# A change to a kernel

A Trainium2 kernel in Tile. Each change is traced through the code before it is run; then its result is given, and at the end why.

## The inputs

From the reference program:

~~~python
D_MODEL = 1024
BATCH = 1
SEQ = 512
DEPTH = 2
N_A_LAYERS = DEPTH // 2
N_B_LAYERS = DEPTH - N_A_LAYERS
N_DENSE_FFN = (DEPTH + 1) // 2
N_MOE_FFN = DEPTH // 2
S5_GROUP = 16
S5_GROUPS = D_MODEL // S5_GROUP
S5_STATE = 64
S5_DT_MIN = 1e-3
S5_DT_MAX = 1e-1
MLA_HEADS = 8
QK_NOPE = 128
QK_ROPE = 64
V_DIM = 128
Q_LORA = 256
KV_LORA = 128
ROPE_THETA = 10000.0
Q_BLOCK = 128
FFN_DIM = 2816
N_EXPERTS = 8
TOP_K = 2
EXPERT_DIM = 3584
ROUTE_BLOCK = 128
ALPHA = (2.0 * DEPTH) ** 0.25
BETA = (8.0 * DEPTH) ** -0.25
LN_EPS = 1e-5
RMS_EPS = 1e-6
kernel_name = 'yoco_s5_mla_moe_deepnorm'
~~~

The reference program's inputs, by name, type and shape:

~~~text
x: float32 [1, 512, 1024]
s5_lam_re: float32 [1, 64, 64]
s5_lam_im: float32 [1, 64, 64]
s5_log_step: float32 [1, 64]
s5_b_re: float32 [1, 64, 64, 16]
s5_b_im: float32 [1, 64, 64, 16]
s5_c_re: float32 [1, 64, 16, 64]
s5_c_im: float32 [1, 64, 16, 64]
s5_d: float32 [1, 1024]
s5_w_glu: float32 [1, 1024, 2048]
mla_q_w_a: float32 [1, 1024, 256]
mla_q_norm: float32 [1, 256]
mla_q_w_b: float32 [1, 256, 1536]
mla_o_w: float32 [1, 1024, 1024]
kv_w_a: float32 [1024, 192]
kv_norm: float32 [128]
kv_w_b: float32 [128, 2048]
ffn_w_in: float32 [1, 1024, 5632]
ffn_w_out: float32 [1, 2816, 1024]
moe_router: float32 [1, 1024, 8]
moe_w_in: float32 [1, 8, 1024, 7168]
moe_w_out: float32 [1, 8, 3584, 1024]
ln_g: float32 [2, 2, 1024]
ln_b: float32 [2, 2, 1024]
~~~

## The kernel

This version passes the check below. Parts that the changes do not touch are left out, as marked.

~~~python
import math
from contextlib import ExitStack
import concourse.bass as bass
import concourse.tile as tile
from concourse import mybir
F = mybir.dt.float32
R = mybir.dt.float32r
H = mybir.dt.float16
I32 = mybir.dt.int32
AF = mybir.ActivationFunctionType
OP = mybir.AluOpType
AX = mybir.AxisListType
D = 1024
KD = 8
SEQ = 512
TT = 4
G, NP, GC = 64, 64, 16
L = 8
NJ = SEQ // L
# ... lines 20 to 22 left out
NE = 8
# ... lines 24 to 39 left out
WS = 1024.0
XS = 16.0
HS = 16.0
GS = 16384.0
LNS = 608
# ... lines 45 to 51 stand in the diff
        self.t = [a, b]
    def __getitem__(self, key):
        k = key[1]
        if isinstance(k, slice):
            return self.t[k.start // 4][(key[0], slice(k.start % 4, k.start % 4 + k.stop - k.start)) + key[2:]]
        return self.t[k // 4][(key[0], k % 4) + key[2:]]
class Stream:
# ... lines 59 to 62 left out
    def load(self, upto, alloc=None):
        while self.loaded < min(upto, len(self.chunks)):
            i = self.loaded
            dst = alloc() if alloc else self.k.big.tile([128, 2048], F, name="raw", tag="r8", bufs=6)
            for ap, lo, hi, view in self.chunks[i]:
                d = dst[:, lo:hi]
                self.k.nc.sync.dma_start(view(d) if view else d, ap)
# ... lines 70 to 100 left out
class Kernel:
    def __init__(self, tc, A, out, dev=None):
        self.tc, self.nc, self.A, self.out = tc, tc.nc, A, out
        self.dev = dev or {}
        self.pools = []
        self.nps = 8
    def pool(self, name, side, **kw):
        p = self.tc.alloc_tile_pool(name=name, bufs=1, side=side, **kw)
        self.pools.append(p)
        return p
    def close(self):
        for p in reversed(self.pools):
            if not p._released:
                p.release()
# ... lines 115 to 130 left out
        self.before = p.tile([128, 128], H, name="before")
        nc.vector.tensor_scalar(self.before, jp, 0.0, None, op0=OP.is_gt)
# ... lines 133 to 157 left out
    def load_gb(self, layer, which, eng=None):
        g = self.gbp.tile([128, 2, D], F, name="gb", tag="gb", bufs=1)
        for i, n in enumerate(("ln_g", "ln_b")):
            src = self.A[n][layer, which]
            (eng or self.nc.gpsimd).dma_start(g[:, i], bass.AP(tensor=src.tensor, offset=src.offset, ap=[[0, 128], [1, D]]))
        self.gb = g
        self.junk = self.gbp.tile([128, D], mybir.dt.bfloat16, name="junk", tag="junk", bufs=1)
    def ln(self, x, sums, t=None, by=1.0):
        V = self.nc.vector
        m = self.ln_sq(x, sums)
        if t is not None:
# ... lines 169 to 171 left out
        if t is None:
            self.ln_norm([m], by)
        else:
            r, = self.rsqrt([m[2]], 1.0 / D, 1e-5 * by * by)
        yield
        if t is None:
# ... lines 178 to 181 left out
    def ln_sq(self, x, sums):
        nc = self.nc
        V = nc.vector
        nm = self.small([128, 1], "ln_nm")
        if sums.shape[1] == 2:
            V.tensor_scalar(nm, sums[:, 0:1], sums[:, 1:2], -1.0 / D, op0=OP.add, op1=OP.mult)
        else:
            V.tensor_reduce(nm, sums, axis=AX.X, op=OP.add)
            V.tensor_scalar(nm, nm, -1.0 / D, None, op0=OP.mult)
        ss = self.small([128, 1], "ln_ss")
        nc.scalar.activation(self.junk, x, AF.Square, bias=nm, accum_out=ss)
        return x, nm, ss
    def ln_norm(self, ms, by=1.0):
        nc = self.nc
        rs = self.rsqrt([ss for _, _, ss in ms], 1.0 / D, 1e-5 * by * by)
        nbs = [self.small([128, 1], "ln_nb") for _ in ms]
        for (x, nm, ss), r, nb in zip(ms, rs, nbs):
            nc.vector.tensor_mul(nb, nm, r)
        for (x, nm, ss), r, nb in zip(ms, rs, nbs):
            nc.scalar.activation(x, x, AF.Identity, scale=r, bias=nb)
    def ln_gb(self, x, cut=LNS):
        nc = self.nc
        g, b = self.gb[:x.shape[0], 0], self.gb[:x.shape[0], 1]
        for eng, c in ((nc.vector, slice(0, cut)), (nc.gpsimd, slice(cut, D)))[cut == 0:]:
            eng.tensor_mul(x[:, c], x[:, c], g[:, c])
            eng.tensor_add(x[:, c], x[:, c], b[:, c])
    def bank(self, name="ps"):
        return self.ps.tile([128, 512], F, name=name, tag="ps", bufs=self.nps)
    def transpose_tt(self, src, tt):
        nc = self.nc
        for hf in range(2):
            p = self.bank()
            for i in range(4):
                k = hf * 4 + i
                nc.tensor.transpose(p[:, i * 128:(i + 1) * 128], src[:, k * 128:(k + 1) * 128], self.ident)
# ... lines 217 to 222 left out
        for _ in range(n):
            self.nc.tensor.matmul(p, self.identr, self.identr[:, None].to_broadcast([128, 4, 128]), start=True, stop=True)
    def mm3(self, out, lh, ll, rh, rl, first, last, **kw):
        mm = self.nc.tensor.matmul
        mm(out, lh, rh, start=first, stop=False, **kw)
# ... lines 228 to 237 stand in the diff
            k = 2 * kp + j
            o = k % 4 * 512
            self.mm3(acc, self.xh[:, k, ts], self.xl[:, k, ts], w[0][:, o:o + 512], w[1][:, o:o + 512], k == 0, k == KD - 1)
    def glu_quarter(self, q, st, before=None):
        acc = [self.bank("glu") for _ in range(TT)]
        for kp in range(4):
            if kp % 2 == 0:
                w = st.get(2 * q + kp // 2, not before)
            if before:
                before(kp)
            for tt in range(TT):
                self.glu_mms(acc[tt], tt, kp, w)
                if kp == 3:
                    self.glu_evac(q, tt, acc[tt])
    def glu_last(self, st):
# ... lines 253 to 256 left out
        def mms(tt):
            acc[tt] = self.bank("glu")
            for kp in range(4):
                self.glu_mms(acc[tt], tt, kp, ws[kp // 2])
        def evac(tt):
            self.glu_evac(3, tt, acc.pop(tt))
            ln[tt] = self.ln(self.X[:, tt], self.lsum[:, tt],
                             room[:, tt % 2 * D:(tt % 2 + 1) * D] if tt in GLU_FAST else None)
# ... lines 265 to 276 left out
        do = {"M": mms, "E": evac, "s": lambda tt: next(ln[tt]), "T": lambda tt: self.transpose_tt(self.X[:, tt], tt),
              "c": conv, "a": half(0), "b": half(256)}
        for f, i in GLU_ORDER.split():
# ... lines 280 to 287 left out
    def ffn_chunks(self):
        w = self.A["ffn_w_in"][0].rearrange("(k p) (v f) -> p k v f", p=128, v=2)
        c = []
        for f in range(NF):
            c.append([(w[:, :, v, f * 128:(f + 1) * 128], v * 1024, (v + 1) * 1024,
                       lambda d: d.rearrange("p (k f) -> p k f", k=KD)) for v in range(2)])
        w = self.A["ffn_w_out"][0].rearrange("(f p) d -> p f d", p=128)
        for f in range(0, NF, 2):
            c.append([(w[:, f:f + 2], 0, 2048, lambda d: d.rearrange("p (f d) -> p f d", f=2))])
# ... lines 297 to 300 left out
    def ffn_f(self, f, w, t0, t1):
# ... lines 302 to 305 left out
        for v, p in enumerate((pg, pu)):
# ... lines 307 to 345 left out
    def out_mms(self, acc, a, tt, w, first, last):
        ts = slice(tt * 128, (tt + 1) * 128)
        for k in range(2):
            for hf in range(2):
                s = slice(k * D + hf * 512, k * D + (hf + 1) * 512)
                self.mm3(acc[hf], a[0][:, k, ts], a[1][:, k, ts], w[0][:, s], w[1][:, s], first and k == 0, last and k == 1)
    def residual(self, tt, acc, t=None):
        sums = self.small([128, 2], "res_s")
# ... lines 354 to 358 left out
    def mla_chunks(self):
# ... lines 360 to 362 left out
        for kk in range(2):
            c.append([(wk[:, 4 * kk:4 * kk + 4], 0, 768, lambda d: d.rearrange("p (k n) -> p k n", k=4)),
                      (wq[:, 4 * kk:4 * kk + 4], 768, 1792, lambda d: d.rearrange("p (k n) -> p k n", k=4))])
        wb = self.A["mla_q_w_b"][0].rearrange("(k p) (h n) -> p k h n", p=128, n=192)
        c.append([(wb[:, k, :, 128:192], k * 512, (k + 1) * 512, lambda d: d.rearrange("p (h n) -> p h n", n=64))
# ... lines 368 to 394 left out
    def mla_a(self, tt, wa):
# ... lines 396 to 414 left out
        k2 = kr[:, 0]
# ... lines 416 to 458 left out
    def mla_rope_t(self, tt):
        nc = self.nc
        ts = slice(tt * 128, (tt + 1) * 128)
        for hf in range(2):
            pt = self.ps.tile([128, 512], H, name="ps", tag="ps", bufs=8)
# ... lines 464 to 492 left out
    def mla_scores(self, h, qb, qk):
# ... lines 494 to 497 left out
        mm = nc.tensor.matmul
# ... lines 499 to 504 left out
    def mla_soft(self, qb, p):
        nc = self.nc
        n = (qb + 1) * 128
        nm = self.small([128, 1], "sm_m")
# ... lines 509 to 536 left out
    def mla_pv(self, h):
# ... lines 538 to 542 left out
        mm = nc.tensor.matmul
        mm(p, vh[:, 0, hs], ph[:, 0], start=True, stop=False)
        for kb in range(1, 4):
            s = slice(kb * 128, 512)
            self.mm3(p[:, s], vh[:, kb, hs], vl[:, kb, hs], ph[:, kb, s], pl[:, kb, s], False, False,
                     skip_group_check=True)
# ... lines 549 to 551 left out
    def mla(self, st):
# ... lines 553 to 613 left out
        pt = self.slot("pt", low=True)
        self.pt = [pt[:, :2048], pt[:, 2048:]]
# ... lines 616 to 621 left out
        part = {}
# ... lines 623 to 737 left out
    def route(self, lg):
# ... lines 739 to 748 left out
        s3 = [128, TT, NE]
# ... lines 750 to 774 left out
        pp = self.bank()
# ... lines 776 to 794 left out
        self.pr = p.tile([128, TT, NE], F, name="pr")
# ... lines 796 to 798 left out
        V.tensor_reduce(self.pr, t4, axis=AX.X, op=OP.add)
# ... lines 800 to 802 left out
        def late():
# ... lines 804 to 822 left out
            self.at = p.tile([128, 2 * NE], I32, name="at")
# ... lines 824 to 877 left out
    def where(self, r):
# ... lines 879 to 886 left out
        for s0 in range(0, cap, 128):
            n = min(128, cap - s0)
            ps = self.gbank()
# ... lines 890 to 915 left out
        for part, x in enumerate((self.xfh, self.xfl)):
# ... lines 917 to 990 left out
    def moe_out(self, i):
# ... lines 992 to 999 left out
        for ft in range(2):
# ... lines 1001 to 1007 left out
            for dt in range(KD):
                b, o = divmod(dt, 3)
                s = slice(ft * D + dt * 128, ft * D + (dt + 1) * 128)
                self.mm3(y[:, b, o * cap:(o + 1) * cap], woh[:, s], wol[:, s], hh, hl, first and o == 0, last,
                         skip_group_check=True)
# ... lines 1013 to 1037 left out
        for s0 in range(0, cap, 128):
# ... lines 1039 to 1050 left out
    def moe_sum(self):
# ... lines 1052 to 1062 left out
        sums, nm, ss, nb, sc = (self.hp.tile([128, TT], F, name="sum_" + n) for n in "abcde")
        self.sums = ss
# ... lines 1065 to 1090 left out
        for step in STEPS:
# ... lines 1092 to 1094 left out
    def moe(self, late):
# ... lines 1096 to 1103 left out
        for part in range(3):
# ... lines 1105 to 1115 left out
        at = [0] * len(PLAN)
        rows = []
# ... lines 1118 to 1135 left out
        for i in range(tot + 1):
# ... lines 1137 to 1153 left out
            if i > 0:
                self.moe_out(i - 1)
                r, c = MOE[i - 1]
                if c == NCH - 1 and r != LAST:
                    self.moe_y(r)
                    if r in self.ys:
                        rows.append(self.moe_rows(r))
                    if r == RANKS[0]:
                        rows += [self.where(q) for q in RANKS[1:]]
        for w in [rows] + work:
            for g in w:
                list(g)
    def finish(self):
# ... lines 1167 to 1174 left out
        sums = self.small([128, 2], "res_s")[:cap]
# ... lines 1176 to 1184 left out
        nc.gpsimd.indirect_dma_start(out=self.out.rearrange("b s d -> (b s) d"),
                                     out_offset=bass.IndirectOffsetOnAxis(ap=self.at[:cap, 2 * LAST:2 * LAST + 1], axis=0), in_=v, in_offset=None)
# ... lines 1187 to 1194 left out
        ps = self.gbank()
        nc.tensor.matmul(ps[:, :TT + 2], self.ones, bad, start=True, stop=True)
        nb = p.tile([128, 1], F, name="nb")
        V.tensor_reduce(nb, ps[:, :TT + 2], axis=AX.X, op=OP.add)
# ... lines 1199 to 1201 left out
    def general(self, flag):
        nc, tc, A = self.nc, self.tc, self.A
        V, mm = nc.vector, nc.tensor.matmul
        reg = nc.values_load(flag[0:1, 0:1], min_val=0, max_val=1,
                             skip_runtime_bounds_check_because="the result of a comparison")
        with tc.If(reg > 0):
            p = self.pool("general", "right")
            ps = self.pool("general_ps", None, space=bass.MemoryType.PSUM)
            X = self.X
            xt = p.tile([128, KD, 512], F, name="gxt")
            acc = p.tile([128, TT, D], F, name="gacc")
            self.gb = p.tile([128, 2, D], F, name="ggb")
            self.junk = p.tile([128, D], mybir.dt.bfloat16, name="gjunk")
            def bank():
                return ps.tile([128, 512], F, name="gp", tag="gp", bufs=8)
            def weights(src, c=slice(0, 512), t=None):
                t = p.tile([128, 512], F, name="gw0", tag="gw0", bufs=2) if t is None else t
                nc.sync.dma_start(t[:, c], src)
                return t
            def tile(name, *shape):
                return p.tile([128, *shape], F, name=name, tag=name, bufs=1)
            def tok(tt):
                return slice(tt * 128, (tt + 1) * 128)
            def flip(dst, src):
                for tt in range(TT):
                    for k in range(dst.shape[1]):
                        b = bank()
                        nc.tensor.transpose(b[:, :128], src[:, tt, tok(k)], self.ident)
                        V.tensor_copy(dst[:, k, tok(tt)], b[:, :128])
            def scaled(dst, src):
                for tt in range(TT):
                    V.tensor_scalar(dst[:, tt], src[:, tt], ALPHA, None, op0=OP.mult)
            def norm(rows, layer, which):
                for i, n in enumerate(("ln_g", "ln_b")):
                    src = A[n][layer, which]
                    nc.sync.dma_start(self.gb[:, i], bass.AP(tensor=src.tensor, offset=src.offset, ap=[[0, 128], [1, D]]))
                for tt in range(TT):
                    sums = self.small([128, 1], "fin_s")
                    V.tensor_reduce(sums, rows[:, tt], axis=AX.X, op=OP.add)
                    list(self.ln(rows[:, tt], sums))
            def gated(w_in, w_out, nf, gate):
                wi = w_in.rearrange("(k p) (v f) -> p k v f", p=128, v=2)
                wo = w_out.rearrange("(f p) d -> p f d", p=128)
                with tc.For_i(0, nf, 1) as f:
                    w = tile("gw", KD, 2, 128)
                    for v in range(2):
                        nc.sync.dma_start(w[:, :, v], wi[:, :, v, bass.ds(f * 128, 128)])
                    w2 = tile("gw2", D)
                    nc.sync.dma_start(w2, wo[:, bass.ds(f, 1)].rearrange("p o d -> p (o d)"))
                    b = [bank() for _ in range(2)]
                    for v in range(2):
                        for k in range(KD):
                            mm(b[v], w[:, k, v], xt[:, k], start=k == 0, stop=k == KD - 1)
# ... lines 1255 to 1257 left out
                    for tt in range(TT):
                        for hf in range(2):
                            y = bank()
                            mm(y, h[:, tok(tt)], w2[:, hf * 512:(hf + 1) * 512], start=True, stop=True)
                            a = acc[:, tt, hf * 512:(hf + 1) * 512]
                            if gate is None:
# ... lines 1264 to 1266 left out
            for dp in range(4):
                y = tile("gy", L, 2, 4, GC)
                nc.sync.dma_start(y.rearrange("p t i q c -> p (t i q c)"), self.YD[dp * 128:(dp + 1) * 128])
                for t0 in (0, 4):
                    b = bank()
                    for t in range(4):
                        nc.tensor.transpose(b[:, tok(t)], y[:, t0 + t].rearrange("j i q c -> j (i q c)"), self.ident)
# ... lines 1274 to 1285 stand in the diff
                    sg = tile("gh", 512)
                    nc.scalar.activation(sg, b[1][tt], AF.Sigmoid)
                    V.tensor_mul(sg, b[0][tt], sg)
                    V.scalar_tensor_tensor(X[:, tt, c], X[:, tt, c], ALPHA, sg, op0=OP.mult, op1=OP.add)
            norm(X, 0, 0)
            flip(xt, X)
# ... lines 1292 to 1298 left out
            for k in range(KD):
                w = weights(A["kv_w_a"][k * 128:(k + 1) * 128], slice(0, 192))
                weights(A["mla_q_w_a"][0, k * 128:(k + 1) * 128], slice(192, 448), w)
                for tt in range(TT):
                    mm(b[tt][:, :448], xt[:, k, tok(tt)], w[:, :448], start=k == 0, stop=k == KD - 1)
            gain = tile("ggain", 384)
            for n, c in (("kv_norm", slice(0, 128)), ("mla_q_norm", slice(128, 384))):
                src = A[n]
                nc.sync.dma_start(gain[:, c], bass.AP(tensor=src.tensor, offset=src.offset, ap=[[0, 128], [1, c.stop - c.start]]))
# ... lines 1308 to 1310 left out
            def rope(dst, src, tt):
                n = src.shape[1]
                t = tile("grope", 512)[:, :n * 64].rearrange("p (h v n) -> p h v n", h=n, v=2)
                for v in range(2):
                    V.tensor_mul(t[:, :, v], src[:, :, 1 - v], self.cs[:, tt, 1 + v, None].to_broadcast([128, n, 32]))
                    V.tensor_mul(dst[:, :, v], src[:, :, v], self.cs[:, tt, 0, None].to_broadcast([128, n, 32]))
# ... lines 1317 to 1337 left out
            for k in range(2):
                w = p.tile([128, 512], F, name="gw0", tag="gw0", bufs=2)
                nc.sync.dma_start(w.rearrange("p (h n) -> p h n", n=64), wb[:, k, :, 128:192])
                for tt in range(TT):
                    mm(b[tt], cT[:, k, tok(tt)], w, start=k == 0, stop=k == 1)
# ... lines 1343 to 1347 left out
            for h in range(HEADS):
                qT, kT, v = tile("gqt", 512), tile("gkt", 512), tile("gv", TT, 128)
                b = bank()
                for k in range(2):
                    mm(b, weights(wb[:, k, h, 0:128], slice(0, 128))[:, :128], cT[:, k], start=k == 0, stop=k == 1)
                nc.scalar.activation(qT, b, AF.Copy, scale=root)
                b = bank()
                mm(b, weights(wkv[:, h, 0], slice(0, 128))[:, :128], cT[:, 2], start=True, stop=True)
                V.tensor_copy(kT, b)
                w = weights(wkv[:, h, 1], slice(0, 128))
                for tt in range(TT):
                    b = bank()
                    mm(b[:, :128], cT[:, 2, tok(tt)], w[:, :128], start=True, stop=True)
# ... lines 1361 to 1364 left out
                for qb in range(TT):
                    n = (qb + 1) * 128
                    b = bank()
                    mm(b[:, :n], qT[:, tok(qb)], kT[:, :n], start=True, stop=False)
                    mm(b[:, :n], qrT[:, tok(qb)], krT[:, :n], start=False, stop=True)
# ... lines 1370 to 1372 left out
                    nm, s = self.small([128, 1], "gnm"), self.small([128, 1], "gsm")
                    V.tensor_reduce(nm, e[:, :n], axis=AX.X, op=OP.max, negate=True)
                    nc.scalar.activation(e[:, :n], e[:, :n], AF.Exp, bias=nm, accum_out=s)
# ... lines 1376 to 1383 left out
                    for kb in range(qb + 1):
                        mm(b[:, :128], v[:, kb], pT[:, kb], start=kb == 0, stop=kb == qb)
                    V.tensor_copy(xt[:, h, tok(qb)], b[:, :128])
            for c in (slice(0, 512), slice(512, 1024)):
                b = [bank() for _ in range(TT)]
                for k in range(KD):
                    w = weights(A["mla_o_w"][0, k * 128:(k + 1) * 128, c])
                    for tt in range(TT):
                        mm(b[tt], xt[:, k, tok(tt)], w, start=k == 0, stop=k == KD - 1)
# ... lines 1393 to 1400 left out
            for tt in range(TT):
                b = bank()
                for k in range(KD):
                    mm(b[:, :NE], xt[:, k, tok(tt)], wr[:, k], start=k == 0, stop=k == KD - 1)
# ... lines 1405 to 1407 left out
            s3 = [128, TT, NE]
            emb = em[:, None, :].to_broadcast(s3)
            m, ix, g = ([tile(f"g{n}{i}", TT) for i in range(2)] for n in ("m", "ix", "g"))
            for i in range(2):
                V.tensor_reduce(m[i], lt, axis=AX.X, op=OP.max)
                V.tensor_tensor(eq, lt, m[i][:, :, None].to_broadcast(s3), op=OP.is_equal)
                V.tensor_mul(eq, eq, emb)
                V.tensor_reduce(ix[i], eq, axis=AX.X, op=OP.min)
                if i == 0:
                    V.tensor_tensor(oh, emb, ix[0][:, :, None].to_broadcast(s3), op=OP.is_equal)
# ... lines 1418 to 1423 left out
            V.tensor_mul(G, oh, g[0][:, :, None].to_broadcast(s3))
            V.tensor_tensor(oh, emb, ix[1][:, :, None].to_broadcast(s3), op=OP.is_equal)
            V.tensor_mul(oh, oh, g[1][:, :, None].to_broadcast(s3))
# ... lines 1427 to 1433 left out
            ps.release()
            p.release()
    def s5_loads(self):
        nc = self.nc
        A = self.A
        p = self.r2
        self.b = p.tile([128, 2, 32, GC], F, name="b")
# ... lines 1441 to 1448 left out
        for i, n in enumerate(("s5_b_re", "s5_b_im")):
            nc.scalar.dma_start(self.b[:, i], A[n][0].rearrange("(g r) p c -> (r p) g c", r=2))
        self.bz = self.big.tile([128, 2 * 16 * 64 + GC], F, name="s5_bz", tag="r8", bufs=6)
# ... lines 1452 to 1454 left out
        for i, n in enumerate(("s5_c_re", "s5_c_im")):
            src = A[n][0].rearrange("g c p -> (g c) p").rearrange("(k q) p -> q k p", q=128)
            for r in range(2):
                nc.sync.dma_start(self.cin[:, i, :, r], src)
        x = A["x"][0].rearrange("(j t) d -> j t d", t=L)
        self.xj = []
        for q in range(2):
            t = self.wp.tile([128, 4096], F, name="xj", tag="wf", bufs=2)[:NJ].rearrange("j (t d) -> j t d", t=L)
            for c in (0, 256):
                nc.sync.dma_start(t[:, :, c:c + 256], x[:, :, q * 512 + c:q * 512 + c + 256])
            self.xj.append(t)
    def s5_tile(self, name, shape=(128, 32), dtype=F):
        return self.r2.tile(list(shape), dtype, name="s5_" + name)
    def s5_params(self):
        nc = self.nc
        V = nc.vector
        T = self.s5_tile
# ... lines 1472 to 1474 left out
        ps = self.bank()
        nc.tensor.transpose(ps[:, :96], self.prm_in, self.ident[:96, :96])
        prm = T("prm", (128, 3, 32))
        V.tensor_copy(prm, ps[:, :96].rearrange("p (a g) -> p a g", a=3))
        lr, li, ls = prm[:, 0], prm[:, 1], prm[:, 2]
        def expm1(x, nm):
            c, n, r, q, s, e = (T(nm + str(i)) for i in range(6))
# ... lines 1482 to 1495 left out
        th = T("th")
        V.tensor_mul(th, li, dt)
        k = T("k")
# ... lines 1499 to 1503 left out
        w = self.w = T("w", (128, 4, 32))
        sh = T("sh")
        nc.scalar.activation(w[:, 2], th, AF.Sin)
        nc.scalar.activation(sh, th, AF.Sin, scale=0.5)
        a = T("a")
        V.tensor_mul(a, lr, dt)
        em1, mag = expm1(a, "em")
        cm1 = T("cm1")
# ... lines 1512 to 1514 left out
        P = self.pw = self.r1.tile([128, 3, 4, 32], F, name="s5_pw")
        m1 = T("m1")
# ... lines 1517 to 1520 left out
        t = T("t", (128, 2, 32))
        den = T("den", (128, 2, 32))
# ... lines 1523 to 1525 left out
        f = T("f", (128, 4, 32))
# ... lines 1527 to 1535 left out
        V.tensor_scalar(f[:, 1], f[:, 2], -1.0, None, op0=OP.mult)
        for i in range(3):
            if i:
                re, im = P[:, i - 1, 0], P[:, i - 1, 2]
                V.tensor_mul(t[:, 0], re, re)
                V.tensor_mul(t[:, 1], im, im)
# ... lines 1542 to 1548 stand in the diff
    def s5_phases(self, mag):
        P = self.nc.gpsimd
        t = self.s5_tile("pt", (128, 2, 32))
        c = self.wp2 = self.s5_tile("wp", (128, 9, 4, 32))
        P.tensor_copy(c[:, 0, 0:3:2], self.w[:, 0:3:2])
        for i in range(9):
# ... lines 1555 to 1573 left out
    def s5_decay(self):
        self.dec = self.big.tile([128, 32, NJ], F, name="dec", tag="r8", bufs=6)
        self.nc.scalar.activation(self.dec, self.m8[:, :, None].to_broadcast([128, 32, NJ]), AF.Copy)
        self.nc.vector.memset(self.dec[:, :, 0:1], 0.0)
    def s5_e(self, eng, h):
        E = self.big.tile([128, 2, 16, NJ], F, name="s5_E", tag="r8", bufs=6)
        eng.memset(E[:, 0, :, 0:1], 1.0)
        eng.memset(E[:, 1, :, 0:1], 0.0)
        for i in range(6):
            n = 1 << i
            self.cmul(eng, E[:, :, :, n:2 * n], E[:, :, :, 0:n], self.wp2[:, 3 + i, :, h * 16:h * 16 + 16], 0, 16)
        return E
    def power(self, eng, i, h):
# ... lines 1587 to 1593 stand in the diff
        for g in range(g0, g1, step):
# ... lines 1595 to 1601 stand in the diff
            xs = x[:, :, s]
            eng.tensor_mul(t, self.swap(xs), ci[:, :, s, None].to_broadcast(sh))
            if n >= 64 and eng is self.nc.vector:
                for i in range(step):
                    eng.scalar_tensor_tensor(dst[:, :, g + i], x[:, :, g + i], one[:, 0, g + i:g + i + 1], t[:, :, i],
                                             op0=OP.mult, op1=OP.add)
                continue
            eng.tensor_mul(dst[:, :, s], xs, cr[:, :, s].to_broadcast(sh))
            eng.tensor_add(dst[:, :, s], dst[:, :, s], t)
    @staticmethod
    def swap(x):
        return bass.AP(tensor=x.tensor, offset=x.offset + x.ap[1][0], ap=[x.ap[0], [-x.ap[1][0], 2]] + list(x.ap[2:]))
    def s5_u(self):
        nc = self.nc
        xg = self.big.tile([128, 2048], F, name="s5_xg", tag="r8", bufs=6)[:NJ]
        xg = xg.rearrange("j (v g t c) -> j v g t c", v=2, t=L, c=GC)
        def copy(b):
            nc.scalar.activation(xg[:, b % 2], self.xj[b // 4][:, :, b % 4 * 128:(b % 4 + 1) * 128].rearrange(
                "j t (g c) -> j g t c", c=GC), AF.Copy)
# ... lines 1621 to 1624 left out
        for b in range(8):
# ... lines 1626 to 1631 left out
            nc.scalar.activation(self.U[:, b * 8:(b + 1) * 8], p.rearrange("p (g j) -> p g j", g=8), AF.Copy)
    def s5_a(self, eng, h):
        A = self.wp.tile([128, 2, 16, L * GC], F, name="s5_A", tag="wf", bufs=2)
        at = lambda t0, t1: A[:, :, :, t0 * GC:t1 * GC]
        hs = slice(h * 16, h * 16 + 16)
        pw = lambda i: self.power(eng, i, h)
        self.cmul(eng, at(7, 8), self.bb[:, :, hs], pw(0), 0, 16)
        self.cmul(eng, at(6, 7), at(7, 8), pw(0), 0, 16)
        self.cmul(eng, at(4, 6), at(6, 8), pw(1), 0, 16)
        self.cmul(eng, at(0, 4), at(4, 8), pw(2), 0, 16, one=self.pw[:, 2, :, hs])
        return A
    def s5_in(self, h, A, E):
        nc = self.nc
        V = nc.vector
        S = self.S
        V.memset(S[:, :, h * 16:h * 16 + 16, 0:1], 0.0)
# ... lines 1648 to 1657 left out
        for b in range(4):
            q = self.bank()
            for hh in range(2):
# ... lines 1661 to 1663 left out
                for i in range(2):
                    g = (h * 16 + b * 4 + hh * 2 + i) * 2
                    for part in range(2):
                        o = ((hh * 2 + i) * 2 + part) * 64
                        for par in range(2):
                            rows = slice(par * 64, par * 64 + 64)
                            nc.tensor.matmul(q[rows, o:o + 64], at[:, i, part, rows], self.U[:, g + par],
                                             start=True, stop=True)
            u = q.rearrange("p (g a j) -> p a g j", a=2, j=64)[:, :, :, 0:NJ - 1]
            s = S[:, :, h * 16 + b * 4:h * 16 + b * 4 + 4, 1:NJ]
            self.turn(s, u, E[:, :, b * 4:b * 4 + 4, 1:NJ], True)
# ... lines 1675 to 1682 stand in the diff
        for part in range(2):
            op = V.tensor_add if back == (part == 0) else V.tensor_sub
            op(dst[:, part], dst[:, part], t[:, part])
    def s5_scan(self, h, E):
        V = self.nc.vector
        hs = slice(h * 16, h * 16 + 16)
        dec = self.dec[:, hs].rearrange("p g j -> p (g j)")
        for part in range(2):
            s = self.S[:, part, hs].rearrange("p g j -> p (g j)")
            V.tensor_tensor_scan(s, dec, s, 0.0, op0=OP.mult, op1=OP.add)
        for b in range(4):
            s = self.S[:, :, h * 16 + b * 4:h * 16 + b * 4 + 4, 1:NJ]
            self.turn(s, s, E[:, :, b * 4:b * 4 + 4, 1:NJ], False)
    def s5_c(self):
        nc = self.nc
        for part in range(2):
            for hf in range(2):
# ... lines 1700 to 1704 left out
                for par in range(2):
                    rows = slice(par * 64, par * 64 + 64)
                    nc.scalar.activation(self.O[rows, part, hf * 16:hf * 16 + 16, 0:GC], pv[rows, :, par], AF.Copy,
                                         scale=-1.0 if part else 1.0)
    def s5_o(self, eng, h):
        hs = slice(h * 16, h * 16 + 16)
        ot = lambda l0, l1: self.O[:, :, hs, l0 * GC:l1 * GC]
        for i, n in enumerate((1, 2, 4)):
            self.cmul(eng, ot(n, 2 * n), ot(0, n), self.power(eng, i, h), 0, 16, conj=True, one=self.pw[:, i, :, hs])
    def s5_dd(self):
        V = self.nc.vector
        p = self.r2
        eye = p.tile([128, 2 * GC], F, name="s5_eye")
        V.tensor_reduce(eye, self.ident.rearrange("p (q c) -> p c q", q=4), axis=AX.X, op=OP.add)
        dr = p.tile([8, 2, 4, 2, GC], F, name="s5_dr")
        d4 = self.d8.rearrange("k (v q c) -> k v q c", v=2, c=GC)
        ps = self.bank()
        for v in range(2):
            V.tensor_copy(dr[:, v], d4[:, v, :, None].to_broadcast([8, 4, 2, GC]))
            self.nc.tensor.transpose(ps[:, v * 8:v * 8 + 8], dr[:, v].rearrange("k q s c -> k (q s c)"), self.ident[:8, :8])
        self.dd = self.r3.tile([128, 2, 8, 2 * GC], F, name="s5_dd")
        sh = [128, 2, 8, 2 * GC]
        dq = ps[:, :16].rearrange("p (v k) -> p v k", v=2)
        V.tensor_tensor(self.dd, dq[:, :, :, None].to_broadcast(sh), eye[:, None, None, :].to_broadcast(sh), op=OP.mult)
    def s5_bz(self, h):
        hs = slice(h * 16, h * 16 + 16)
        for par in range(2):
            rows = slice(par * 64, par * 64 + 64)
            self.nc.scalar.activation(self.bz[rows, GC:].rearrange("p (a g s c) -> p a g s c", a=2, s=4, c=GC)[:, :, :, 2 * par],
                                      self.bb[rows, :, hs], AF.Copy)
    def s5_t(self, h):
        self.T[h] = self.r1.tile([128, 32, 128], F, name="s5_T", tag="s5_T", bufs=1)
        return self.T[h]
    def s5_k(self, h):
        nc = self.nc
        mm = nc.tensor.matmul
        T = self.T[h]
        K = self.big.tile([128, 2, 4, 128], F, name="s5_K", tag="r8", bufs=6)
        for v in range(2):
            b = self.bank()
            for k in range(4):
# ... lines 1746 to 1748 left out
                O = [self.O[:, :, h * 16 + pr] for pr in prs]
                own, late = ([[self.bz[:, part * 1024 + pr * 64 + sh:part * 1024 + pr * 64 + sh + 64]
                               for part in range(2)] for pr in prs] for sh in (GC, 0))
                for w in range(2):
                    mm(o[w], own[w][0], O[w][:, 0], start=True, stop=False, tile_position=(0, w * 64))
                mm(b[:, k * 128:k * 128 + 2 * GC], self.ident, self.dd[:, v, h * 4 + k], start=False, stop=False,
                   skip_group_check=True)
                for part in range(2):
                    for w in range(2):
                        mm(o[w][:, GC:], late[w][part], O[w][:, part, :128 - GC], start=False, stop=False,
                           tile_position=(0, w * 64), skip_group_check=True)
                for w in range(2):
                    mm(o[w], own[w][1], O[w][:, 1], start=False, stop=True, tile_position=(0, w * 64))
            nc.scalar.activation(K[:, v], b.rearrange("p (k n) -> p k n", k=4), AF.Copy)
        for t in range(0, 128, 32):
            for w in range(4):
# ... lines 1765 to 1788 stand in the diff
        nc.gpsimd.dma_start(self.YD[dp * 128:(dp + 1) * 128], y.rearrange("p t i q c -> p (t i q c)"))
    def s5_xt(self, h):
        t = self.big.tile([128, 2, 4, 512], H, name="xt", tag="r8", bufs=6)
        self.xh.t[h], self.xl.t[h] = t[:, 0], t[:, 1]
    def s5_act(self, dp):
        nc = self.nc
        y = self.ydt.pop(dp)
        for t0 in (0, 4):
            p = self.bank()
            if dp % 2:
                pt = p.rearrange("p (r j t) -> p t r j", t=4, r=2)
                pv = p.rearrange("p (r j t) -> p r j t", t=4, r=2)
            else:
                pt = p.rearrange("p (t r j) -> p t r j", t=4, r=2)
                pv = p.rearrange("p (t r j) -> p r j t", t=4, r=2)
            for t in range(4):
                nc.tensor.transpose(pt[:, t], y[:, t0 + t].rearrange("j i q c -> j (i q c)"), self.ident)
            hi, lo = (x[:, 2 * dp:2 * dp + 2].rearrange("p r (j t) -> p r j t", t=L)[:, :, :, t0:t0 + 4]
                      for x in (self.xh, self.xl))
            nc.scalar.activation(hi, pv, AF.Copy)
            nc.vector.tensor_sub(lo, pv, hi)
    def run(self):
        nc, tc = self.nc, self.tc
        phases = self.dev.get("phases", "all")
        self.consts()
        dram = self.pool("scratch", None, space=bass.MemoryType.DRAM)
# ... lines 1815 to 1823 stand in the diff
        self.big = self.pool("big", "left")
        if phases != "moe":
            V = nc.vector
            self.r1 = self.pool("s5_1", "right")
            self.U = self.r1.tile([128, G, NJ], F, name="s5_U")
            self.S = self.r1.tile([128, 2, 32, NJ], F, name="s5_S")
            self.O = self.r1.tile([128, 2, 32, L * GC], F, name="s5_O")
            self.r3 = self.pool("s5_3", "right")
            self.r2 = self.pool("s5_2", "right")
            self.T, self.ydt = {}, {}
# ... lines 1834 to 1852 left out
            E.append(self.s5_e(nc.gpsimd, 1))
            self.s5_bz(1)
            self.r2.release()
# ... lines 1856 to 1859 left out
            self.s5_y(0)
            self.s5_o(V, 1)
            self.s5_y(1)
            self.T.clear()
# ... lines 1864 to 1867 left out
            del A1
            st.convert(1)
            self.s5_act(0)
            self.s5_act(1)
            self.s5_k(1)
# ... lines 1873 to 1880 stand in the diff
            self.r3.release()
            self.s5_xt(1)
            self.X = self.pool("x", "left").tile([128, TT, D], F, name="X")
            nc.sync.dma_start(self.X, self.A["x"][0].rearrange("(t p) d -> p t d", p=128))
            self.gbp = self.pool("gb", "left")
            self.tp = self.pool("glu_t", "left")
            self.lsum = self.small([128, TT, 4], "lsum", bufs=1)
# ... lines 1888 to 1897 stand in the diff
            self.r1.release()
            self.load_gb(0, 0, nc.sync)
            self.sl = self.pool("s8_low", "right")
            self.sp = self.pool("s8", "right")
            self.h = {}
            self.glu_quarter(1, st)
            def ahead(kp):
                if kp == 2:
# ... lines 1906 to 1916 left out
            self.sp.release()
        else:
            self.X = self.pool("x", "left").tile([128, TT, D], F, name="X")
# ... lines 1920 to 1932 left out
            self.sp.release()
# ... lines 1934 to 1936 left out
        keep, late = self.route(self.lg)
# ... lines 1938 to 1941 left out
        self.ps.release()
        self.hp = self.pool("moe_h", "right")
        self.pg = self.pool("psG", None, space=bass.MemoryType.PSUM)
        self.py = self.pool("psY", None, space=bass.MemoryType.PSUM)
# ... lines 1946 to 1948 left out
        self.moe(late)
        flag = self.finish()
        self.va = None
        self.hp.release()
        self.sl.release()
        self.op.release()
        self.xep.release()
        self.py.release()
        self.pg.release()
        self.wp.release()
        self.general(flag)
        self.close()
def body(tc, A, out, dev=None):
    with tc.manual_schedule():
        Kernel(tc, A, out, dev).run()
_INS = ['x', 's5_lam_re', 's5_lam_im', 's5_log_step', 's5_b_re', 's5_b_im', 's5_c_re', 's5_c_im',
        's5_d', 's5_w_glu', 'mla_q_w_a', 'mla_q_norm', 'mla_q_w_b', 'mla_o_w', 'kv_w_a', 'kv_norm', 'kv_w_b',
# ... lines 1966 to 1972 left out
def kernel(**inputs):
# ... lines 1974 to 1981 left out
    outs = [nc.dram_tensor(f"out_{i}_dram", s, mybir.dt.from_np(_np.dtype(d)), kind="ExternalOutput").ap()
            for i, (s, d) in enumerate(_OUTS)]
# ... lines 1984 to 1987 left out
~~~

## The check

Each version is built for the chip and then run in the instruction-level simulator with its race detector on. The run must end, and the outputs must be finite and agree with the reference within bounds. A version can fail by a data race, a semaphore race, a deadlock, NaN or inf, wrong values, a read of memory that it has not written, or a refusal by the build. The simulator fills memory that was never written with NaN and refuses most reads of bytes that still belong to an earlier tile. Tile gives a tile its slot at its first write; tiles of one tag take their slots in the order in which the code first writes them, while other ready work may be reordered; a deadlock over slots is found when the kernel is built.

## Change 1, to the kernel above

~~~diff
--- before.py
+++ after.py
@@ -45,7 +45,7 @@
 PS = 1024.0
 GLU_FAST = (2, 3)
 MLA_ORDER = "O0 R0 s0 s0 O1 R1 s1 s0 s1 O2 R2 s2 s1 s2 T0 O3 R3 s3 s2 s3 p0 T1 s3 g0 a0 T2 a1 A0 T3 a2 A1 r0 a3 q0 A2 r1 v0 q1 v1 t0 A3 r2 v2 t1 q2 r3 k0 v3 t2 q3 t3"
-GLU_ORDER = "M0 c2 E0 s0 M1 M2 E1 s1 s0 s1 s0 s1 T0 E2 s2 s2 T1 M3 E3 s2 s3 s3 s3 a0 T2 T3 a1 b0 c4 c3 b1"
+GLU_ORDER = "M0 c2 E0 s0 M1 M2 E1 s1 s0 s1 s0 s1 M3 T0 E2 s2 s2 T1 E3 s2 s3 s3 s3 a0 a1 T2 T3 b0 c4 c3 b1"
 RSQRT = 519526879.0
 class Halves:
     def __init__(self, a, b):
@@ -228,10 +228,19 @@
         mm(out, lh, rl, start=False, stop=False, **kw)
         mm(out, ll, rh, start=False, stop=last, **kw)
     def glu_chunks(self):
-        w = self.A["s5_w_glu"][0].rearrange("(k g r c) (v n) -> k r g c v n", k=4, r=2, c=GC, v=2)
-        return [[(w[kp, r, :, :, v, q * 256:(q + 1) * 256], o + v * 256, o + (v + 1) * 256, None)
-                 for kp in (k2, k2 + 1) for r in range(2) for v in range(2) for o in ((kp - k2) * 1024 + r * 512,)]
+        return [[(src, o + v * 256, o + (v + 1) * 256, view)
+                 for kp in (k2, k2 + 1) for r in range(2) for v in range(2) for o in ((kp - k2) * 1024 + r * 512,)
+                 for src, view in self.glu_rows(kp, r, v * D + q * 256, 256)]
                 for q in range(4) for k2 in (0, 2)]
+    def glu_rows(self, kp, r, c, n):
+        w = self.A["s5_w_glu"][0]
+        row = 2 * D
+        ap = lambda g, k, m: bass.AP(tensor=w.tensor, offset=w.offset + (kp * 16 + g) * GC * row + c,
+                                     ap=[[4 * GC * row, k], [row, m * GC], [1, n]][k == 1:])
+        part = lambda a, b: lambda d: d[a * GC:b * GC]
+        if r:
+            return [(ap(1, 4, 2), None)]
+        return [(ap(0, 1, 1), part(0, 1)), (ap(3, 3, 2), part(1, 7)), (ap(15, 1, 1), part(7, 8))]
     def glu_mms(self, acc, tt, kp, w):
         ts = slice(tt * 128, (tt + 1) * 128)
         for j in range(2):
@@ -1274,12 +1283,13 @@
                     V.tensor_copy(xt[:, 2 * dp:2 * dp + 2].rearrange("p r (j t) -> p r t j", t=L)[:, :, t0:t0 + 4],
                                   b.rearrange("p (t r j) -> p r t j", t=4, r=2))
             nc.sync.dma_start(X, A["x"][0].rearrange("(t p) d -> p t d", p=128))
-            wg = A["s5_w_glu"][0].rearrange("(k g r c) (v n) -> k r g c v n", k=4, r=2, c=GC, v=2)
             for c in (slice(0, 512), slice(512, 1024)):
                 b = [[bank() for _ in range(TT)] for _ in range(2)]
                 for k in range(KD):
                     for v in range(2):
-                        w = weights(wg[k // 2, k % 2, :, :, v, c])
+                        w = p.tile([128, 512], F, name="gw0", tag="gw0", bufs=2)
+                        for src, view in self.glu_rows(k // 2, k % 2, v * D + c.start, 512):
+                            nc.sync.dma_start(view(w) if view else w, src)
                         for tt in range(TT):
                             mm(b[v][tt], xt[:, k, tok(tt)], w, start=k == 0, stop=k == KD - 1)
                 for tt in range(TT):
@@ -1542,7 +1552,7 @@
                 V.tensor_sub(P[:, i, 0], t[:, 0], t[:, 1])
                 V.scalar_tensor_tensor(P[:, i, 2], re, 2.0, im, op0=OP.mult, op1=OP.mult)
             V.tensor_scalar(P[:, i, 1::2], P[:, i, 2, None, :].to_broadcast([128, 2, 32]), -1.0, None, op0=OP.mult)
-        self.pwp = self.pt.tile([128, 3, 4, 32], F, name="s5_pwp")
+        self.pwp = self.pp.tile([128, 3, 4, 32], F, name="s5_pwp")
         nc.scalar.activation(self.pwp, P, AF.Copy)
         self.bb = self.r3.tile([128, 2, 32, GC], F, name="s5_bb")
         self.cmul(V, self.bb, self.b, f, 0, 32)
@@ -1587,7 +1597,7 @@
         return (self.pwp if eng is self.nc.vector else self.pw)[:, i, :, h * 16:h * 16 + 16]
     def cmul(self, eng, dst, x, cf, g0, g1, conj=False, one=None):
         n = x.shape[3]
-        step = min(g1 - g0, 512 // n)
+        step = min(g1 - g0, (256 if eng is self.nc.vector else 512) // n)
         cr = cf[:, 0, None, :, None]
         ci = cf[:, 2:4] if conj else cf[:, 1:3]
         nm = "s5_ctv" if eng is self.nc.vector else "s5_ctp"
@@ -1595,7 +1605,7 @@
             s = slice(g, g + step)
             sh = [128, 2, step, n]
             if eng is self.nc.vector:
-                t = self.pt.tile([128, 2, 512], F, name=nm, tag=nm, bufs=1)[:, :, :step * n]
+                t = self.pt.tile([128, 2, 256], F, name=nm, tag=nm, bufs=1)[:, :, :step * n]
             else:
                 t = self.r3.tile([128, 2, 512], F, name=nm, tag=nm, bufs=1)[:, :, :step * n]
             t = t.rearrange("p a (g n) -> p a g n", n=n)
@@ -1675,8 +1685,7 @@
     def turn(self, dst, x, E, back):
         V = self.nc.vector
         sh = list(x.shape)
-        t = self.pt.tile([128, 2, 512], F, name="s5_ctv", tag="s5_ctv", bufs=1).rearrange(
-            "p a (i n) -> p (a i n)", n=4 * NJ)[:, :8 * NJ]
+        t = self.pt.tile([128, 2, 256], F, name="s5_ctv", tag="s5_ctv", bufs=1).rearrange("p a n -> p (a n)")
         t = t.rearrange("p (a g n) -> p a g n", a=2, g=4)[:, :, :, :sh[3]]
         V.tensor_mul(t, self.swap(x), E[:, 1, None].to_broadcast(sh))
         V.tensor_mul(dst, x, E[:, 0, None].to_broadcast(sh))
@@ -1765,24 +1774,37 @@
                 (nc.gpsimd if h and w == 3 else nc.sync).dma_start(T[t:t + 32, w * 8:w * 8 + 8, t:],
                                   K[w * 32:w * 32 + 32, :, :, :128 - t].rearrange("p a b n -> p (a b) n"))
     def s5_y(self, dp):
+        self.s5_ys(dp, self.s5_yt(dp))
+    def s5_yt(self, dp):
+        mm = self.nc.tensor.matmul
+        T = self.T[dp // 2]
+        ps = []
+        for dt in (2 * dp, 2 * dp + 1):
+            p = self.bank()
+            for q in range(4):
+                for par in range(2):
+                    o = (par ^ q % 2) * 64
+                    mm(p[o:o + 64, q * 128:(q + 1) * 128], self.U[:, 2 * (dt * 4 + q) + par],
+                       T[:, (q % 2 * 2 + par) * 8 + q // 2 * 4 + dt % 4], start=q == 0, stop=False,
+                       tile_position=(0, o), skip_group_check=True)
+            ps.append(p)
+        return ps
+    def s5_ys(self, dp, ps):
         nc = self.nc
         mm = nc.tensor.matmul
         y = self.r1.tile([128, L, 2, 4, GC], F, name="s5_y", tag="s5_y", bufs=2)
-        T = self.T[dp // 2]
         halves = [slice(par * 64, par * 64 + 64) for par in range(2)]
-        for i in range(2):
+        for i, p in enumerate(ps):
             dt = 2 * dp + i
-            p = self.bank()
-            for q in range(4):
-                pr = dt * 4 + q
-                c = slice(q * 128, (q + 1) * 128)
-                for par, rows in enumerate(halves):
-                    mm(p[rows, c], self.U[:, 2 * pr + par], T[:, (q % 2 * 2 + par) * 8 + q // 2 * 4 + dt % 4], start=True, stop=False,
-                       tile_position=(0, par * 64))
+            for q0 in (0, 2):
                 for part in range(2):
-                    for par, rows in enumerate(halves):
-                        mm(p[rows, c], self.S[rows, part, pr, 0:NJ], self.O[rows, part, pr], start=False,
-                           stop=part == 1, tile_position=(par * 64, par * 64))
+                    for q in (q0, q0 + 1):
+                        pr = dt * 4 + q
+                        for par, rows in enumerate(halves):
+                            o = (par ^ q % 2) * 64
+                            mm(p[o:o + 64, q * 128:(q + 1) * 128], self.S[rows, part, pr, 0:NJ], self.O[rows, part, pr],
+                               start=False, stop=q0 == 2 and part == 1 and q == 3, tile_position=(par * 64, o),
+                               skip_group_check=True)
             nc.scalar.activation(y[:, :, i].rearrange("j t q c -> j q t c"),
                                  p.rearrange("j (q t c) -> j q t c", q=4, t=L), AF.Gelu_apprx_tanh)
         self.ydt[dp] = y
@@ -1815,9 +1837,8 @@
         self.XD = dram.tile([SEQ + 128, D], F, name="XD")
         self.YD = dram.tile([SEQ, D], F, name="YD")
         if phases != "moe":
-            self.ps = self.pool("psS", None, space=bass.MemoryType.PSUM)
-            self.nps = 5
-            self.pt = self.pool("psT", None, space=bass.MemoryType.PSUM)
+            self.pp, self.pt, self.ps = (self.pool("ps" + n, None, space=bass.MemoryType.PSUM) for n in "ptS")
+            self.nps = 6
         else:
             self.ps = self.pool("psA", None, space=bass.MemoryType.PSUM)
         self.wp = self.pool("w", "right")
@@ -1873,8 +1894,9 @@
             self.bz = None
             self.s5_scan(1, E[1])
             E = self.dec = None
-            self.pt.release()
-            self.ps.release()
+            self.pwp = None
+            for p in (self.ps, self.pt, self.pp):
+                p.release()
             self.nps = 8
             self.ps = self.pool("psA", None, space=bass.MemoryType.PSUM)
             st.load(2)
@@ -1888,10 +1910,11 @@
             def before(kp):
                 if kp == 2:
                     self.s5_y(2)
-                    self.s5_y(3)
+                    late = self.s5_yt(3)
                     self.s5_act(2)
+                    self.s5_ys(3, late)
+                if kp == 3:
                     self.s5_act(3)
-                if kp == 3:
                     st.convert(3)
             self.glu_quarter(0, st, before)
             self.T = None
~~~

### Trace

1. The hunks, in order.
- `GLU_ORDER`: `M3` moves ahead of `T0`, and `a1` moves ahead of `T2 T3`.
- `glu_chunks` and new `glu_rows`: hand-built DRAM patterns for the GLU weight rows, one DMA for r=1 and three for r=0.
- `general`: the `gw0` tile is filled through `glu_rows`.
- `s5_params`: `pwp` moves to the new PSUM pool `pp`.
- `cmul`: the vector step is capped by 256//n, and the PSUM scratch `s5_ctv` becomes [128,2,256].
- `turn`: the same scratch, flattened.
- `s5_y` splits into `s5_yt` and `s5_ys`, with new output partitions `o`, new start flags and a new matmul order.
- `run`: pools pp, pt, ps, with `nps` 6; release of three pools; reordered `before`.

2. PSUM space. `pwp` is 3·4·32·4 = 1536 B, one bank. The scratch is 2·256·4 = 2048 B, one bank. With six `ps` banks the total is 8 banks, 16 KiB, exactly full. Before it was 5 + 1 + 2 = 8. The release order ps, pt, pp reverses the allocation order.

3. `cmul` on vector. n=16 gives step 16 and step·n = 256. n=32 gives step 8, n=64 gives step 4, and both reach 256. In `s5_e`, which runs `cmul` on gpsimd, n=1..32 gives min(16, 512//n) = 16. Each step divides 16 and 32, so no group is skipped. Are there two PSUM tensor inputs in one instruction? `tensor_mul(t, swap(xs), ci)` reads SBUF x and one coefficient. `tensor_add(dst, dst, t)` reads one PSUM input. The `scalar_tensor_tensor` takes `one` from SBUF `pw` and t from PSUM. All are legal. In `turn`, 512 elements = 2·4·64, which matches the `8 * NJ` of the old slice.

4. Partition swap in `s5_yt`. `par ^ q % 2` parses as par ^ (q%2). Output half o/64 at column block q therefore holds parity par = half ^ (q%2). For dt = 2dp+i, the group is g = 16dp + 8i + 2q + par.
- Half r=0, slots (i,q) = 0..7: q=0→0, 1→3, 2→4, 3→7, then 8, 11, 12, 15.
- Half r=1: 1, 2, 5, 6, 9, 10, 13, 14.
`s5_act` transposes `(i q c)` onto partitions and splits columns as `r j`, so block 2dp+r of xh needs weight rows in exactly these orders.

5. `glu_rows` against those lists. `row` = 2048.
- r=1: `ap(1,4,2)` starts at group 1, steps 4 groups four times, with 32 rows each: (1,2),(5,6),(9,10),(13,14). That is 128 rows and matches.
- r=0: group 0 goes to partitions 0–15. `ap(3,3,2)` gives (3,4),(7,8),(11,12) to partitions 16–111. Group 15 goes to partitions 112–127. This matches.
- `[k == 1:]` drops the outer dim when k=1.
- Highest row: kp=3, group 63, row 1023, column at most 1024+768+255 = 2047, in bounds.
In `load`, `view(d)` slices partitions, and the three pieces are disjoint and cover all 128. The `general` path reads YD with the same layout and uses the same rows, so it agrees too. Only `xh`, `xl` and YD carry the permuted order.

6. Accumulation flags in `s5_yt`. The Trainium skill, "PSUM — Partial Sum Buffer", states that a first matmul clears the written-bits of the whole bank on the quadrants it writes, and that a later matmul overwrites where the bit is clear.
- q=0, par=0, start: clears quadrants 0–1. par=1, start: clears quadrants 2–3. Both write columns 0–127.
- q=1..3 carry no start, find clear bits in their own columns and overwrite.
- `s5_ys` then adds two parts onto every (half, q) block, whose bits are set.
Each block ends as U·T + S0·O0 + S1·O1, as before. No other start reaches this bank between `s5_yt(3)` and `s5_ys(3)`, since `s5_act(2)` takes its own banks.

7. Row tiles in `s5_ys`. The same page warns that different row tiles must not write one bank × quadrant at the same time, and TensorE queue order does not separate them. The old code had row tile 0 writing only partitions 0–63 and row tile 64 writing only 64–127, so the two never met in a quadrant. The new sequence for q0=0, part=0 is:
- q=0, par=0: tile (0,0), partitions 0–63, columns 0–127
- q=0, par=1: tile (64,64), partitions 64–127
- q=1, par=0: tile (0,64), partitions 64–127, columns 128–255
- q=1, par=1: tile (64,0), partitions 0–63
The second and third matmuls are adjacent, use row tiles 64 and 0, and both write quadrants 2–3 of bank `p`. Disjoint columns do not help, since the collision is per bank × quadrant. The pattern repeats: part=1, q=0, par=0 is tile (0,0) directly after tile (64,0), both into quadrants 0–1. Does anything order them? Both write one tile `p`, two TensorE writes get queue order only, no other engine's instruction stands between them, and `skip_group_check` concerns accumulation groups only. The Trainium skill, "TensorE: Matmul & The Clock Gate", has matmuls in distinct row groups running concurrently, starting a few ns apart, and each of these streams 128 columns. The pair overlaps: a PSUM bank conflict, first met in `s5_y(0)`.

8. Bank slots in `before`. `glu_quarter` makes four `acc` tiles, written at kp=0, leaving four of eight. At kp=2, `s5_y(2)` takes two, freed by its Gelus. `s5_yt(3)` holds two until `s5_ys(3)`. `s5_act(2)` takes two more once those of `s5_y(2)` are free. The peak is 4+2+2 = 8, and each release depends only on earlier work, so no cycle forms. The tag `s5_y` has bufs=2: y2 and y3 are live, y0 and y1 were consumed by `s5_act(0)` and `s5_act(1)`. The matmuls at kp=2 read xh blocks 4–5 from `s5_act(2)`. Those at kp=3 read blocks 6–7 from `s5_act(3)`, which `before(3)` issues ahead of them.

9. `GLU_ORDER`. `M3` reads `xh[:, k, ts]` for tt=3 and `T0`, `T1` write other token columns, so the values hold. Banks: acc2 and acc3 plus two for `T0` is four. `half` is left out, so what `a1` reads cannot be traced. With `half(0)` presumably tokens 0–255, `T0` and `T1` still precede it, and `a0` already stood before `T2` in the same place.

10. Weighing. Space, indices, flags and slots close. The one fault shown by the printed lines is step 7: adjacent matmuls from row tiles 0 and 64 into the same bank and quadrants with only queue order, present on every schedule from `s5_y(0)` on. The remaining doubt is whether the builder or the detector treats this pair differently. The forecast is a PSUM bank conflict reported as a data race.

Verdict before the run: it fails with a data race (chance of passing: 35 in 100).

### Result

The version failed with a data race.

~~~text
PsumBankConflict: PSUM bank conflict (core 0): PE WRITE(ps_873) and the earlier PE WRITE(ps_873) both use PSUM bank 4, partitions 64-95, and nothing orders them: the earlier instruction is PE instruction #285 and engine PE is only synchronized with PE instructions through #267. PSUM collision: two Tensor Engine matmuls from different row tiles (stationary operands at SBUF partitions 64 and 0, tiling mode 64x64) write the same PSUM bank quadrant (partitions 64-127 and 64-127) without ordering. The PE array runs different row tiles of one tiling mode concurrently; on trn2 this is NRT error 1004 (PSUM_COLLISION) at 4 or more fp32 columns per matmul and silently wrong sums at 1-2 columns.
Prior Instruction I-893 :  PE Matmult out=[dt.float32@ps_873_set+32768:[[512, 64], [1, 128]]] in=[dt.float32@s5_O_101_set+524288:[[8192, 64], [1, 128]], dt.float32@s5_S_100_set+262144:[[4096, 64], [1, 64]]] start_tensor_calc=False stop_tensor_calc=False tile_size=(64, 64) tile_position=(64, 64) 
Current Instruction I-894 :  PE Matmult out=[dt.float32@ps_873_set+32896:[[512, 64], [1, 128]]] in=[dt.float32@s5_O_101_set+128:[[8192, 64], [1, 128]], dt.float32@s5_S_100_set+64:[[4096, 64], [1, 64]]] start_tensor_calc=False stop_tensor_calc=False tile_size=(64, 64) tile_position=(0, 64) 
~~~

## Trying a fix

Step 7 found it: I-893 is q=0, par=1 at tile (64, 64), and I-894 is q=1, par=0 at tile (0, 64), both in `s5_ys` on ps_873, partitions 64-127. The swap `par ^ q % 2` needs even and odd q in separate banks, which two tiles per dp already provide.

~~~diff
--- before.py
+++ after.py
@@ -1780,11 +1780,11 @@
         T = self.T[dp // 2]
         ps = []
-        for dt in (2 * dp, 2 * dp + 1):
+        for e in range(2):
             p = self.bank()
-            for q in range(4):
+            for u in range(4):
                 for par in range(2):
-                    o = (par ^ q % 2) * 64
-                    mm(p[o:o + 64, q * 128:(q + 1) * 128], self.U[:, 2 * (dt * 4 + q) + par],
-                       T[:, (q % 2 * 2 + par) * 8 + q // 2 * 4 + dt % 4], start=q == 0, stop=False,
+                    o = (par ^ e) * 64
+                    mm(p[o:o + 64, u * 128:(u + 1) * 128], self.U[:, 2 * (8 * dp + 2 * u + e) + par],
+                       T[:, (e * 2 + par) * 8 + u % 2 * 4 + (2 * dp + u // 2) % 4], start=u == 0, stop=False,
                        tile_position=(0, o), skip_group_check=True)
             ps.append(p)
@@ -1795,17 +1795,16 @@
         y = self.r1.tile([128, L, 2, 4, GC], F, name="s5_y", tag="s5_y", bufs=2)
         halves = [slice(par * 64, par * 64 + 64) for par in range(2)]
-        for i, p in enumerate(ps):
-            dt = 2 * dp + i
-            for q0 in (0, 2):
-                for part in range(2):
-                    for q in (q0, q0 + 1):
-                        pr = dt * 4 + q
-                        for par, rows in enumerate(halves):
-                            o = (par ^ q % 2) * 64
-                            mm(p[o:o + 64, q * 128:(q + 1) * 128], self.S[rows, part, pr, 0:NJ], self.O[rows, part, pr],
-                               start=False, stop=q0 == 2 and part == 1 and q == 3, tile_position=(par * 64, o),
-                               skip_group_check=True)
-            nc.scalar.activation(y[:, :, i].rearrange("j t q c -> j q t c"),
-                                 p.rearrange("j (q t c) -> j q t c", q=4, t=L), AF.Gelu_apprx_tanh)
+        for u in range(4):
+            for part in range(2):
+                for e, p in enumerate(ps):
+                    pr = 8 * dp + 2 * u + e
+                    for par, rows in enumerate(halves):
+                        o = (par ^ e) * 64
+                        mm(p[o:o + 64, u * 128:(u + 1) * 128], self.S[rows, part, pr, 0:NJ], self.O[rows, part, pr],
+                           start=False, stop=part == 1, tile_position=(par * 64, o),
+                           skip_group_check=True)
+        for e, p in enumerate(ps):
+            nc.scalar.activation(y.rearrange("j t i q c -> j (i q) t c")[:, e::2],
+                                 p.rearrange("j (u t c) -> j u t c", u=4, t=L), AF.Gelu_apprx_tanh)
         self.ydt[dp] = y
         nc.gpsimd.dma_start(self.YD[dp * 128:(dp + 1) * 128], y.rearrange("p t i q c -> p (t i q c)"))
~~~

With e as the parity of q, each quadrant of either bank sees one 64-row tile. The pair index 8·dp + 2·u + e covers the same eight pairs, and `[:, e::2]` returns them to their places in `y`. The bank count stays two per dp, and the four tile positions still alternate. The risks are the strided output view, the stop flag on every block (as `moe_out` has it), and a later fault in the GLU part whose lines are partly left out. Chance of passing: 80 in 100.

The patched version passed the check.

The passing run confirms that no pair is reported any more and that the values agree; the patched version was not run on a chip. The patch cures the reported collision and keeps the permuted rows. "needs even and odd q in separate banks" is too narrow: a wait between the row tiles would also do. Given up is nearly all of the overlap of the first Gelu with the other bank's matmuls: only the last two matmuls, those of e=1, still come after the last write to the first bank. No hunk was tested alone.

## Why change 1 failed

The rule is in the message and in the Trainium skill, "PSUM — Partial Sum Buffer": TensorE writes from different row tiles of one tiling mode into one bank × quadrant collide unless a wait or an explicit drain orders them. A chip would be harmed (not run). The earlier kernel was protected by `tile_position=(par * 64, par * 64)`, one half per row tile. Both row tiles still share a bank in different quadrants, as before the change; that page's vendor quote says that different row tiles cannot access one bank at the same time, whatever the quadrant, and the simulator pass does not settle it for the chip.

The trace in hindsight. Step 7 decided it and named the reported pair. One claim there is too wide: "row tile 0 writing only partitions 0–63". The old `U`·`T` matmul at `tile_position=(0, par * 64)` also wrote partitions 64–127; it spans all 128 rows, so the claim holds for the 64x64 `S`·`O` matmuls alone.

The result settles step 10's doubt: the detector reports this pair. Step 9 rested on left-out lines (a guessed `half(0)`). The first run stopped before that code mattered; the patched version passed with the new `GLU_ORDER` in it, so the order holds in the check, though the guess about `half` stays unread.

Step 5's "Only `xh`, `xl` and YD carry the permuted order" is also too wide: the `s5_y` tile and the `gy` and `xt` tiles of `general` carry it as well, which does not bear on the fault. The runs showed no second fault.

To carry over. When a change alters `tile_position` or the output partitions of row-tiled matmuls, list for each PSUM tile which row tile writes which quadrants. Two row tiles of one tiling mode reaching the same bank and quadrant without a wait or an explicit drain can collide even on disjoint columns.
